# A change to a kernel

A Trainium2 kernel in raw Bass. Each change is traced through the code before it is run; then its result is given, and at the end why.

## The inputs

From the reference program:

~~~python
D_MODEL = 1024
BATCH = 1
SEQ = 256
DEPTH = 2
CTX_LEN = 256
GRID_W = 64
N_MOD = 9
D_FF = 2816
FFN_RES = 0.5
POOL_WIDTH = 256
POOL_WINDOWS = (2, 4, 8, 16)
POOL_GROUP = POOL_WIDTH // 4
DN_HEADS = 4
DN_DK = 64
DN_DV = 64
DN_CONV = 5
DN_CHUNK = 64
DN_QK = DN_HEADS * DN_DK
DN_VW = DN_HEADS * DN_DV
DN_CONV_CH = 2 * DN_QK + DN_VW
ATT_HEADS = 8
ATT_KV = 2
ATT_GROUP = ATT_HEADS // ATT_KV
ATT_HD = 64
ATT_BLOCK = 128
ROPE_BASE = 10000.0
N_BRANCH = 3
MIX_WIDTH = POOL_WIDTH + DN_VW + ATT_HEADS * ATT_HD
IN_SPLITS = (POOL_WIDTH, DN_CONV_CH, DN_VW, 4 * DN_HEADS,
             ATT_HEADS * ATT_HD, ATT_KV * ATT_HD, ATT_KV * ATT_HD, N_BRANCH * D_MODEL)
IN_COLS = POOL_WIDTH + DN_CONV_CH + DN_VW + 4 * DN_HEADS + ATT_HEADS * ATT_HD + 2 * ATT_KV * ATT_HD + N_BRANCH * D_MODEL
kernel_name = "hybrid_pool_deltanet_gqa_prefix_dit"
F32 = jnp.float32
_drawn_inputs = setup_inputs
def setup_inputs(seed: int = 0) -> dict:
    key = jax.random.key(seed)
    ks = iter(jax.random.split(key, 40))
    D = D_MODEL
    nrm = lambda shape, scale: jax.random.normal(next(ks), shape, F32) * scale
    gain = lambda shape: 1.0 + nrm(shape, 0.02)
    a_log = jnp.log(jax.random.uniform(next(ks), (DEPTH, 2, DN_HEADS), F32, 1.0, 16.0))
    dt = jnp.exp(jax.random.uniform(next(ks), (DEPTH, 2, DN_HEADS), F32, np.log(1e-3), np.log(1e-1)))
    dt_bias = dt + jnp.log(-jnp.expm1(-dt))
    w_branch = jnp.concatenate([nrm((DEPTH, POOL_WIDTH, D), POOL_WIDTH ** -0.5),
                                nrm((DEPTH, DN_VW, D), DN_VW ** -0.5),
                                nrm((DEPTH, ATT_HEADS * ATT_HD, D), (ATT_HEADS * ATT_HD) ** -0.5)], axis=1)
    return {
        "x": nrm((BATCH, SEQ, D), 1.0),
        "c": nrm((BATCH, D), 1.0),
        "ctx": nrm((BATCH, CTX_LEN, D), 1.0),
        "c_ctx": nrm((D,), 1.0),
        "w_ada": nrm((DEPTH, D, N_MOD * D), 0.5 * D ** -0.5),
        "b_ada": nrm((DEPTH, N_MOD * D), 0.02),
        "norm_ffn1": gain((DEPTH, D)),
        "w_ffn1_in": nrm((DEPTH, D, 2 * D_FF), D ** -0.5),
        "w_ffn1_out": nrm((DEPTH, D_FF, D), D_FF ** -0.5),
        "norm_mix": gain((DEPTH, D)),
        "w_in": nrm((DEPTH, D, IN_COLS), D ** -0.5),
        "pool_w": nrm((DEPTH, 4, POOL_GROUP, POOL_GROUP), POOL_GROUP ** -0.5),
        "pool_scale": gain((DEPTH, POOL_WIDTH)),
        "dn_conv": nrm((DEPTH, DN_CONV, DN_CONV_CH), DN_CONV ** -0.5),
        "dn_a_log": a_log,
        "dn_dt_bias": dt_bias,
        "dn_norm": gain((DEPTH, DN_DV)),
        "q_norm": gain((DEPTH, ATT_HD)),
        "k_norm": gain((DEPTH, ATT_HD)),
        "w_branch": w_branch,
        "w_out": nrm((DEPTH, D, D), D ** -0.5),
        "norm_ffn2": gain((DEPTH, D)),
        "w_ffn2_in": nrm((DEPTH, D, 2 * D_FF), D ** -0.5),
        "w_ffn2_out": nrm((DEPTH, D_FF, D), D_FF ** -0.5),
        "norm_final": gain((D,)),
    }
def setup_inputs(seed=0):
    import zlib
    import numpy as np
    out = dict(_drawn_inputs(seed))
    spreads = {}
    factors = {'norm_ffn1': 8.0,
     'norm_mix': 8.0,
     'pool_scale': 8.0,
     'dn_norm': 8.0,
     'q_norm': 8.0,
     'k_norm': 8.0,
     'norm_ffn2': 8.0,
     'norm_final': 2.794}
    for name, (base, spread) in spreads.items():
        noise = np.random.default_rng([zlib.crc32(name.encode()), seed]).standard_normal(out[name].shape)
        drawn = base * np.exp(spread * noise) if base else spread * noise
        out[name] = __import__('jax').numpy.asarray(drawn.astype(out[name].dtype))
    for name, factor in factors.items():
        out[name] = (out[name] * factor).astype(out[name].dtype)
    return out
~~~

## The kernel

This version passes the check below. Parts that the changes do not touch are left out, as marked.

~~~python
from contextlib import ExitStack
import numpy as np
import concourse.bass as bass
from concourse import mybir
F32 = mybir.dt.float32
F32R = mybir.dt.float32r
ACT = mybir.ActivationFunctionType
ALU = mybir.AluOpType
AXX = mybir.AxisListType.X
P = 128
D = 1024
KD = D // P
LAT, CTX = 256, 256
TOK = LAT + CTX
TT = TOK // P
DEPTH = 2
FF = 2816
KF = FF // P
GRID_W = 64
WINDOWS = (2, 4, 8, 16)
HEADS = 4
HD = 64
QH = 8
TAPS = 5
EPS = 1e-6
N_MOD = 9
ADA = N_MOD * KD
OFF_POOL, OFF_QKV, OFF_Z, OFF_BA, OFF_AQ, OFF_AK, OFF_AV, OFF_GATE = 0, 256, 1024, 1280, 1296, 1808, 1936, 2064
CHUNKS = ((0, 6), (6, 12), (12, 17), (17, 22))
N_FFN = 2 * KF + 4 * KD
N_PROJ = 16
N_MIX = N_PROJ + 4 * KD + KD
FFN_BASE = (0, N_FFN + N_MIX, 2 * N_FFN + N_MIX, 3 * N_FFN + 2 * N_MIX)
MIX_BASE = (N_FFN, 3 * N_FFN + N_MIX)
FFN_STAGE = (0, 2, 3, 5)
# ... lines 36 to 41 stand in the diff
ADA_FIRST = 2 * KD
ADA_REST = DEPTH * ADA - ADA_FIRST
ADA_ROUNDS = (KF + KD - 2, KF + 1, KF // 2 + 2)
ADA_BASE = (0, KF + KD - 2, 2 * KF + KD - 1)
assert 2 * sum(ADA_ROUNDS) == ADA_REST
V_ADA, V_N1, V_NM, V_N2, V_PS, V_CONV, V_DN, V_QN, V_KN = 0, 72, 80, 88, 96, 98, 128, 129, 130
N_VEC = 131
LEVELS = (16, 32, 64)
SUB = LEVELS[0]
QUAD = 2 * SUB
PREP_UNITS = ((6, 6), (5, 6))
SPREAD, PACKED = 5, 2
NAT = (4 * QH, 2 * QH)
N_GATE = 3 * KD
GATE_BLOCK, BRANCH_BLOCK = N_PROJ, N_PROJ + N_GATE
SUM_POINTS, NORM_POINTS, LAST_POINTS = 3, 9, 2
LAST_UNITS = (4, 6)
Y_ORDER = (0, 1, 4, 5, 6, 7, 2, 3)
Y_EARLY = 6
POOL_POINTS = (4, 2)
QKV_TILES = (2, 3, 4, 5, 0, 1)
PREP_POINTS = 4
SCAN_UNITS = ((1, 2, 0, 2, 0, 2, 0), (2, 3, 2, 3, 0, 3, 0))
SCAN_POINTS = len(SCAN_UNITS[0])
DELTA_POINTS = PREP_POINTS + 1 + SCAN_POINTS
NORM_ORDER = (4, 5, 6, 7, 8, 0, 1, 2, 3)
def gate_plan(l):
    units = [KD] * SUM_POINTS + [2] * NORM_POINTS + [2] * POOL_POINTS[l] + [(1, 2)[l]] * NAT[l]
    rest = N_GATE * KD - sum(units) - sum(LAST_UNITS) - 2 * sum(SCAN_UNITS[l])
    for w in range(2):
        n = rest * (w + 1) // 2 - rest * w // 2
        units += [PREP_UNITS[l][w]] * PREP_POINTS + [n - PREP_UNITS[l][w] * PREP_POINTS] + list(SCAN_UNITS[l])
    units += LAST_UNITS
    return [sum(units[:i]) for i in range(len(units) + 1)]
def gates_finished(l, p):
    if p < 0 or p + 1 >= len(gate_plan(l)):
        return range(0)
    return range(gate_plan(l)[p] // KD, gate_plan(l)[p + 1] // KD)
def pool_point(l, i):
    return SUM_POINTS + NORM_POINTS + i
def head_point(l, n):
    return pool_point(l, POOL_POINTS[l]) + n
def delta_point(l, w, i):
    return head_point(l, NAT[l]) + w * DELTA_POINTS + i
C_ID, C_SWAP, C_HEADS = 0, 128, 256
N_KEEP = 384
C_TRI, C_LV = N_KEEP, N_KEEP + 256
C_COS = C_LV + len(LEVELS) * 2 * 64
C_SIN = C_COS + LAT
C_MIN = C_SIN + LAT
C_LOW = C_MIN + 2 * P
C_HALF = C_LOW + SUB * SUB
N_CONST = N_KEEP + 2 * D
C_IDR = C_HALF + 8
assert C_IDR + P <= N_CONST
NEVER = -2.0 ** 100
def build_program(nc, a):
    with ExitStack() as ctx:
        def sb(name, shape, dt=F32, at=ctx):
            return at.enter_context(nc.sbuf_tensor(name, shape, dt))
        def sem(name):
            return ctx.enter_context(nc.semaphore(name))
        class Signal:
            def __init__(self, name, *per_layer):
                self.sem = sem(name)
                self.before = [sum(per_layer[:i]) for i in range(len(per_layer))]
            def at(self, layer, n):
                return self.before[layer] + n
        ones = sb("ones", [P, P])
        eps_col = sb("eps_col", [P, 1])
        one_col = sb("one_col", [P, 1])
        vecs = sb("vecs", [P, DEPTH, N_VEC])
        nfin = sb("nfin", [P, KD])
        c_in = sb("c_in", [P, KD, 2])
        c_act = sb("c_act", [P, KD, 2])
        ada_sum = sb("ada_sum", [P, 4])
        scale_first = sb("scale_first", [P, KD, 2])
        sb("pad_rows", [P, 8])
# ... lines 120 to 127 stand in the diff
        w_hi = sb("w_hi", [P, RING, KD * P], F32R)
        ada = sb("ada", [P, 2, KD * P])
        buf_a = sb("buf_a", [P, 2, TOK])
        buf_b = sb("buf_b", [P, 2, TOK])
        rms = sb("rms", [P, TOK])
        inv = sb("inv", [P, TOK])
        consts = sb("consts", [P, N_KEEP])
        with ExitStack() as s:
            c_wide = sb("c_wide", [P, 2, D], at=s)
        with ExitStack() as s:
            masks_r = sb("masks_r", [P, N_CONST - N_KEEP], F32R, at=s)
        ident_r = masks_r[:, C_IDR - N_KEEP:C_IDR - N_KEEP + P]
        masks = sb("masks", [P, N_CONST - N_KEEP])
        gate_sums = nc.dram_tensor("gate_sums", (DEPTH, N_GATE, P, TOK), F32, kind="Internal")
        mod_rest = sb("mod_rest", [P, ADA_REST // 2, 4])
        mod = sb("mod", [P, DEPTH, ADA, 2])
        gain = sb("gain", [P, DEPTH, 3, KD, 2])
        ident = consts[:, C_ID:C_ID + P]
        swap = consts[:, C_SWAP:C_SWAP + P]
        head_ones = consts[:, C_HEADS:C_HEADS + P]
        cos = masks[:, C_COS - N_KEEP:C_COS - N_KEEP + LAT]
        sin = masks[:, C_SIN - N_KEEP:C_SIN - N_KEEP + LAT]
        def tri(d):
            return masks[:, d * P:(d + 1) * P]
        low_mask = masks[:, C_LOW - N_KEEP:C_HALF - N_KEEP]
        def side_rows(z):
            return masks[:, C_HALF - N_KEEP + 2 + z:C_HALF - N_KEEP + 3 + z]
        def minus_rows(h, r):
            return masks[r, C_HALF - N_KEEP + 4 + h:C_HALF - N_KEEP + 5 + h]
        def half_rows(h, r):
            return masks[r, C_HALF - N_KEEP + 2 + h:C_HALF - N_KEEP + 3 + h]
        def mask_never(d):
            return masks_r[:, C_MIN - N_KEEP + d * P:C_MIN - N_KEEP + (d + 1) * P].rearrange(
                "p (o n) -> p o n", o=1).to_broadcast([P, 4, P])
        def mask_level(i):
            return masks[:, C_LV - N_KEEP + i * P:C_LV - N_KEEP + (i + 1) * P].rearrange(
                "p (z o n) -> p z o n", z=2, o=1).to_broadcast([P, 2, 4, 64])
        with ExitStack() as s:
            ada_first = sb("ada_first", [P, ADA_FIRST, KD * P], at=s)
# ... lines 167 to 174 stand in the diff
        qkvT = sb("qkvT", [P, 6, TOK], at=mixer)
        s = ExitStack()
        pre = sb("pre", [P, 2, 2, LAT + 4], at=s)
        conv = sb("conv", [P, 2, TOK], at=s)
        kT = sb("kT", [P, TOK], at=s)
        v_nat = sb("v_nat", [P, TT, P], at=s)
        pool_nat = sb("pool_nat", [P, TT, 2 * P], at=s)
        pool_mats = sb("pool_mats", [P, 2, 4, LAT], at=s)
        pooled = sb("pooled", [P, 2, 2, LAT], at=s)
        prob = sb("prob", [P, 2, TOK], at=s)
        probT = sb("probT", [P, 2, TOK], at=s)
        w_pool = sb("w_pool", [P, 2, HD], at=s)
        ba_rowsT = sb("ba_rowsT", [P, TOK], at=s)
        sb("pad_ba", [P, 2416], at=s)
        ba_raw = sb("ba_raw", [P, KD * P], at=s)
        ba_hi = sb("ba_hi", [P, KD * P], F32R, at=s)
        ba_lo = sb("ba_lo", [P, KD * P], F32R, at=s)
        s.close()
        s = ExitStack()
        k_nat = sb("k_nat", [P, TT, 2 * P], at=s)
        amT = sb("amT", [P, 16, P], at=s)
        tm = sb("tm", [P, 16, P], at=s)
        qkm = sb("qkm", [P, 16, P], at=s)
        q_dec = sb("q_dec", [P, 2, TOK], at=s)
        em = sb("em", [P, 2, 4, P], at=s)
        eg = sb("eg", [P, 2, 4, P], at=s)
        wT = sb("wT", [P, 2, TT, P], at=s)
        state = sb("state", [P, 2, 2, HD], at=s)
        vnew = sb("vnew", [P, 2, 2, HD], at=s)
        ba = sb("ba", [P, TT, 16], at=s)
        ba_rows = sb("ba_rows", [P, 16], at=s)
        beta = sb("beta", [P, TT, 8], at=s)
        beta_minus = sb("beta_minus", [P, TT, 8], at=s)
        gdt = sb("gdt", [P, TT, 8], at=s)
        g_abs = sb("g_abs", [P, TT, 8], at=s)
        g_log = sb("g_log", [P, TT, 8], at=s)
        neg_a = sb("neg_a", [P, 8], at=s)
        g_cum = sb("g_cum", [P, 2, TT, 4], at=s)
        g_exp = sb("g_exp", [P, 2, TT, 4], at=s)
        g_end = sb("g_end", [P, 2, TT, 4], at=s)
        g_state = sb("g_state", [P, 2, 2, TT], at=s)
        stat = sb("stat", [P, 2, 4], at=s)
        g_minus = sb("g_minus", [P, 2, TT, 4], at=s)
        sb("pad", [P, 104], at=s)
        um = sb("um", [P, 16, P], at=s)
        xm = sb("xm", [P, 16, HD], at=s)
        vd_nat = sb("vd_nat", [P, TT, 2 * P], at=s)
        y = sb("y", [P, KD, TOK], at=s)
        s.close()
        oT = qkvT[:, 4:6, :]
        ke = xm
        sub = xm[:, :, :].rearrange("p q n -> p (q n)")
        sub_pack, sub_sum, sub_t, sub_raw = sub[:, 0:512], sub[:, 0:256], sub[:, 256:512], sub[:, 512:1024]
        sub_part, sub_back = sub_raw, sub_raw
        quads = [slice(q * QUAD, (q + 1) * QUAD) for q in range(P // QUAD)]
        def packed(h, q):
            r = quads[q]
            out = []
            for e in range(2):
                c = q * QUAD + e * SUB
                to = sub_pack[r, :].rearrange("p (i z t e) -> p e z t i", z=2, t=8, e=2)[:, e, :, 4 * h:4 * h + 4, :]
                old = amT[r, 4 * h:4 * h + 4, c:c + SUB].rearrange("p (o t) n -> p o t n", o=1)
                out.append((to, old.to_broadcast([QUAD, 2, 4, SUB]), minus_rows(e, r)))
            return out
        def sub_halves(r0, rows, c0, cols, row_step=SUB, col_step=1):
            return bass.AP(xm, 2 * P + r0 * SUB + c0, [[8 * P, P], [(SUB + 1) * SUB // 2, 2], [row_step, rows], [col_step, cols]])
        def sub_terms(at, left):
            if left:
                return bass.AP(xm, at, [[8 * P, P], [SUB, SUB // 2], [0, SUB // 2], [1, SUB // 2]])
            return bass.AP(xm, at, [[8 * P, P], [0, SUB // 2], [1, SUB // 2], [SUB, SUB // 2]])
        def turned_back(q, h):
            r = quads[q]
            c = q * QUAD + h * SUB
            return (tm[r, :, c:c + SUB], sub_back[r, :].rearrange("p (x t h) -> p t x h", t=16, h=2)[:, :, :, h],
                    half_rows(h, r))
        def t_mat(d, q):
            return tm[:, 8 * (1 - d) + q, :]
        def t_old(b, q, n):
            return bass.AP(tm, q * P + b, [[16 * P, P], [8 * P - b, 2], [2 * b, n * 64 // b], [1, b]])
        def t_bank(d, h):
# ... lines 255 to 266 left out
        ps = ctx.enter_context(nc.psum_tensor("ps", [P, 8, 512], F32))
# ... lines 268 to 272 left out
        s_raw = [sem(f"raw_loaded{i}") for i in range(RING)]
# ... lines 274 to 434 left out
        def proj_bank(n):
            return n if n < RING else n % 2
# ... lines 437 to 459 left out
        def _(sp):
# ... lines 461 to 470 left out
            def load(j, b, src, cols=KD * P, wait=True):
                if wait:
                    sp.wait_ge(s_pe, b - RING + 1)
                sp.dma_start(raw[:, j, 0:cols], src).then_inc(s_raw[j], 16)
            def ffn(f):
# ... lines 476 to 481 left out
                with sp.Fori(1 if f == 0 else 0, KF // 2) as it:
                    up(it)
                with sp.Fori(0, KD) as i:
                    for j, (k0, k1) in enumerate(CHUNKS):
                        load(j, b0 + 2 * KF + 4 * i + j, a["w_down"][f, i, :, k0 * P:k1 * P], (k1 - k0) * P)
            def mix(l):
# ... lines 488 to 499 left out
                for n in range(RING):
# ... lines 501 to 508 left out
                for n in range(RING, N_PROJ):
                    load(n % RING, b0 + n, a["w_proj"][l, n])
                for g in range(N_GATE + 4):
                    src = a["w_gate"][l, g] if g < N_GATE else a["w_merge"][l, g - N_GATE]
                    load(g % RING, b0 + GATE_BLOCK + g, src)
# ... lines 514 to 518 left out
                for m in range(4, 2 * KD):
                    src = a["w_merge"][l, m] if m < KD else a["w_out"][l, m - KD]
                    load(m % RING, b0 + BRANCH_BLOCK + m, src)
# ... lines 522 to 534 left out
        def _(pool):
# ... lines 536 to 632 left out
            with pool.Fori(1, KF) as r:
                load_ada(r)
            for k in range(KD):
                if k < KD - 2:
                    load_ada(KF + k)
# ... lines 638 to 652 left out
        def _(act):
# ... lines 654 to 669 left out
            def cast(j, cols=KD * P):
                return act.activation(w_hi[:, j % RING, 0:cols], raw[:, j, 0:cols], ACT.Copy)
            def landed(j, base, it=0):
                act.wait_ge(s_raw[j], 16 * (base // RING + 1) + 16 * it)
            def norm(s, l, which, n):
# ... lines 675 to 698 left out
                for k in range(KD):
# ... lines 700 to 707 left out
                    act.activation(h_hi[:, k, 0:n], buf_b[:, k % 2, 0:n], ACT.Copy).then_inc(s_hhi, 1)
                    if k == KD - 3 and s in FFN_STAGE:
                        casts(2, 4)
            def split_norm(s, l, which):
# ... lines 712 to 732 left out
                def upper(p, k):
                    c = part_cols(s, p, TOK)
                    act.wait_ge(s_act, shifted[k])
                    act.activation(h_hi[:, k, c], norm_slot(k)[:, c], ACT.Copy).then_inc(s_hhi, 1)
# ... lines 737 to 759 left out
            def ffn(f):
                n = n_tok(f)
                b0, p0 = FFN_BASE[f], f * KF
                def finish(q, j):
# ... lines 764 to 766 left out
                    def upper():
                        act.wait_ge(s_mul, p0 + q + 1)
                        act.activation(a_hi[:, q, 0:n], buf_b[:, j, 0:n], ACT.Copy).then_inc(s_ahi, 1)
                    return silu, upper
                def pair(q, j, it=0):
                    silu, upper = finish(q - 1, 1 - j)
                    silu()
                    for m in range(2):
                        landed(2 * (1 - j) + m, b0 + RING, it)
# ... lines 776 to 778 left out
                def down(i, j):
                    k0, k1 = CHUNKS[j]
                    landed(j, b0 + 2 * KF, i)
# ... lines 782 to 784 left out
                with act.Fori(0, KF // 2 - 1) as it:
                    pair(2 * it + 1, 1, it)
                    pair(2 * it + 2, 0, it)
                silu, upper = finish(KF - 2, 0)
# ... lines 789 to 792 left out
                silu, upper = finish(KF - 1, 1)
# ... lines 794 to 797 left out
                with act.Fori(1, KD) as i:
                    for j in range(RING):
                        down(i, j)
            def mixer_act(l):
# ... lines 802 to 831 left out
                def block(n):
                    landed(n % RING, b0 + n - n % RING)
                    cast(n % RING).then_inc(s_hi, 1)
# ... lines 835 to 862 left out
                def y_upper(j):
                    k = Y_ORDER[j]
                    act.activation(a_hi[:, KD + k, 0:no], y[:, k, 0:no], ACT.Copy).then_inc(yhi.sem, 1)
                for n in range(N_PROJ + 3):
                    if n >= RING:
# ... lines 868 to 1038 left out
                for i in range(KD):
# ... lines 1040 to 1043 left out
                    act.activation(a_hi[:, i, 0:no], buf_b[:, 0, 0:no], ACT.Copy).then_inc(mhi.sem, 1)
# ... lines 1045 to 1060 left out
        def _(vec):
# ... lines 1062 to 1098 left out
            def norm(s, n, final=False):
# ... lines 1100 to 1122 left out
                for k in range(KD):
# ... lines 1124 to 1126 left out
                    vec.tensor_tensor(h_lo[:, k, 0:n], buf_b[:, k % 2, 0:n], h_hi[:, k, 0:n].bitcast(F32),
# ... lines 1128 to 1130 left out
            def split_norm(s):
# ... lines 1132 to 1164 left out
                def rest(p, k):
                    c = part_cols(s, p, TOK)
                    vec.wait_ge(s_hhi, KD * part(s, p) + k + 1)
                    vec.tensor_tensor(h_lo[:, k, c], norm_slot(k)[:, c], h_hi[:, k, c].bitcast(F32),
# ... lines 1169 to 1202 left out
            def lower(j, b, cols=KD * P):
                vec.wait_ge(s_hi, b + 1)
                vec.tensor_tensor(w_lo[:, j % RING, 0:cols], raw[:, j, 0:cols],
                                  w_hi[:, j % RING, 0:cols].bitcast(F32), ALU.subtract).then_inc(s_lo, 1)
# ... lines 1207 to 1212 left out
            def ffn(f):
                n, l, which = n_tok(f), f // 2, 2 * (f % 2)
                b0, p0 = FFN_BASE[f], f * KF
# ... lines 1216 to 1220 left out
                def hidden_lower(q, j):
                    vec.wait_ge(s_ahi, p0 + q + 1)
                    vec.tensor_tensor(a_lo[:, q, 0:n], buf_b[:, j, 0:n], a_hi[:, q, 0:n].bitcast(F32),
# ... lines 1224 to 1246 left out
                bd = b0 + 2 * KF
# ... lines 1248 to 1253 left out
                with vec.Fori(0, KF // 2 - 1) as it:
# ... lines 1255 to 1257 left out
                multiply(KF - 2, 0)
                if f < 3:
                    r = r0 + (KF - 2 if f < 2 else KF // 2 - 1)
                    modulate(r, 0)
                    modulate(r, 1)
                hidden_lower(KF - 2, 0)
                down(0, 1)
                multiply(KF - 1, 1)
                hidden_lower(KF - 1, 1)
                if f == 0:
                    modulations(0, 2, 3)
                if f < 2:
                    modulate(r0 + KF - 1, 0)
                    modulate(r0 + KF - 1, 1)
                down(0, 2)
                down(0, 3)
                if f == 0:
                    modulate(KF, 0)
                    modulate(KF, 1)
# ... lines 1277 to 1288 left out
                turn(0, 1, KF + 1 if f == 0 else ADA_BASE[1] + KF if f == 1 else ADA_BASE[2] + KF // 2 if f == 2 else None)
                with vec.Fori(1, KD // 2 - 1) as it:
                    turn(it, 0, KF + 2 * it if f == 0 else None)
                    turn(it, 1, KF + 2 * it + 1 if f == 0 else None)
                turn(KD // 2 - 1, 0, ADA_BASE[2] + KF // 2 + 1 if f == 2 else None)
# ... lines 1294 to 1299 left out
            def mixer_vec(l):
# ... lines 1301 to 1322 left out
                def gates(p):
                    for g in gates_finished(l, p - 1):
                        lower((g + 3) % RING, b0 + GATE_BLOCK + g + 3)
                for n in range(N_PROJ + 3):
                    if n >= RING:
                        lower(n % RING, b0 + n)
# ... lines 1329 to 1508 left out
                def y_lower(j):
                    k = Y_ORDER[j]
                    vec.wait_ge(yhi.sem, yhi.at(l, j + 1))
                    vec.tensor_tensor(a_lo[:, KD + k, 0:no], y[:, k, 0:no], a_hi[:, KD + k, 0:no].bitcast(F32),
                                      ALU.subtract).then_inc(ylo.sem, 1)
                for w in range(2):
# ... lines 1515 to 1528 left out
                    for i, b in enumerate(LEVELS):
# ... lines 1530 to 1539 left out
                        for n in late[i:i + 1]:
                            lower(n % RING, b0 + n)
# ... lines 1542 to 1607 left out
                for i in range(KD):
# ... lines 1609 to 1614 left out
                    lower((i + 3) % RING, bm + i + 3)
                    vec.wait_ge(mhi.sem, mhi.at(l, i + 1))
                    vec.tensor_tensor(a_lo[:, i, 0:no], buf_b[:, 0, 0:no], a_hi[:, i, 0:no].bitcast(F32),
                                      ALU.subtract).then_inc(mlo.sem, 1)
                bo = bm + KD
                for i in range(KD if l else SPLIT_OUT):
                    vec.wait_ge(s_pe, bo + i + 1)
                    add_to_x(i, 7 * i if i < 2 else 4 + i % 2, no, l, 1).then_inc(outd.sem, 1)
                    if i + 3 < KD:
                        lower((i + 3) % RING, bo + i + 3)
# ... lines 1625 to 1652 left out
        def _(pe):
# ... lines 1654 to 1717 left out
            def products(out, rows_hi, rows_lo, j, k, i, n, first, last):
                wh, wl = w_hi[:, j % RING, k * P:(k + 1) * P], w_lo[:, j % RING, k * P:(k + 1) * P]
                c = n if isinstance(n, slice) else slice(0, n)
                pe.matmul(out, wh, rows_hi[:, i, c], start=first, stop=False)
                pe.matmul(out, wh, rows_lo[:, i, c], start=False, stop=False)
                return pe.matmul(out, wl, rows_hi[:, i, c], start=False, stop=last)
            def dense(j, b, bank, n, hi=h_hi, lo=h_lo, at=0):
# ... lines 1725 to 1728 left out
            def first_four(s, b):
                lag = 3
                for p in range(2):
                    c = part_cols(s, p, TOK)
                    def product(m, k):
                        return products(ps[:, m, c], h_hi, h_lo, m, k, k, c, k == 0, k == KD - 1)
# ... lines 1735 to 1751 left out
                    for m in range(2, RING):
# ... lines 1753 to 1758 left out
                            ins.then_inc(s_pe, 1)
            def first_two(s, b, n):
                pe.wait_ge(s_lo, b + 2)
                for k in range(KD):
                    pe.wait_ge(s_h, KD * part(s) + k + 1)
                    for m in range(2):
                        ins = products(ps[:, m, 0:n], h_hi, h_lo, m, k, k, n, k == 0, k == KD - 1)
                        if k == KD - 1:
                            ins.then_inc(s_pe, 1)
            def ffn(f):
                n, s = n_tok(f), FFN_STAGE[f]
                b0, p0 = FFN_BASE[f], f * KF
                def up(q, j):
                    for m in range(2):
                        dense(2 * j + m, b0 + 2 * q + m, 2 * j + m, n).then_inc(s_pe, 1)
                if NORM_PARTS[s] == 2:
                    first_four(s, b0)
                else:
                    first_two(s, b0, n)
                    up(1, 1)
                with pe.Fori(1, KF // 2) as it:
                    for j in range(2):
                        pe.wait_ge(s_mul, p0 + 2 * it + j - 1)
                        up(2 * it + j, j)
                def down(it, j):
                    i = 2 * it + j
                    if not (f == 0 and isinstance(it, int)):
                        pe.wait_ge(s_down, KD * f + i - 1)
                    for m, (k0, k1) in enumerate(CHUNKS):
                        if isinstance(it, int) and i == 0:
                            pe.wait_ge(s_alo, p0 + k1)
                        pe.wait_ge(s_lo, b0 + 2 * KF + 4 * i + m + 1)
                        for k in range(k0, k1):
                            ins = products(ps[:, 4 + j, 0:n], a_hi, a_lo, m, k - k0, k, n, k == 0, k == KF - 1)
                        ins.then_inc(s_pe, 1)
                down(0, 0)
                down(0, 1)
                if f == 3:
                    with pe.Fori(1, KD // 2) as it:
                        down(it, 0)
                        down(it, 1)
                    return
                with pe.Fori(1, KD // 2 - 1) as it:
                    down(it, 0)
                    down(it, 1)
                i, s = KD - 1, (1, 3, 4)[f]
                bd = b0 + 2 * KF + 4 * i
                pe.wait_ge(s_down, KD * f + i - 2)
                for m, (k0, k1) in enumerate(CHUNKS):
                    pe.wait_ge(s_lo, bd - 4 + m + 1)
                    for k in range(k0, k1):
                        ins = products(ps[:, 4, :], a_hi, a_lo, m, k - k0, k, TOK, k == 0, k == KF - 1)
                    ins.then_inc(s_pe, 1)
                pe.wait_ge(s_down, KD * f + i - 1)
                c = part_cols(s, 0, TOK)
                for m, (k0, k1) in enumerate(CHUNKS):
                    pe.wait_ge(s_lo, bd + m + 1)
                    for k in range(k0, k1):
                        ins = products(ps[:, 5, c], a_hi, a_lo, m, k - k0, k, c, k == 0, k == KF - 1)
                ins.then_inc(s_half, 1)
                pe.wait_ge(s_down, KD * f + i)
                c = part_cols(s, 1, TOK)
                for m, (k0, k1) in enumerate(CHUNKS):
                    for k in range(k0, k1):
                        ins = products(ps[:, 4, c], a_hi, a_lo, m, k - k0, k, c, k == 0, k == KF - 1)
                        if k == 3:
                            part_sums(s, 0)
                        if k == 8:
                            part_spread(s, 0)
                    ins.then_inc(s_pe, 1)
            def mixer_pe(l):
                b0, no = MIX_BASE[l], (TOK, LAT)[l]
                first_four(MIX_STAGE[l], b0)
                def head_sum(i, n, bank):
                    pe.wait_ge(hsq.sem, hsq.at(l, i + 1))
                    for t in range(n // P):
                        c = root_cols(l, i) + 2 * t
                        ins = pe.matmul(ps[:, bank, c:c + 2], buf_a[:, i % 2, t * P:(t + 1) * P],
                                        head_ones[:, 0:P:HD], start=True, stop=True)
                    ins.then_inc(hsum.sem, 1)
                pe.wait_ge(bal.sem, bal.at(l, 1))
                for k in range(KD):
                    wh, wl = ba_hi[:, k * P:(k + 1) * P], ba_lo[:, k * P:(k + 1) * P]
                    pe.matmul(ps[:, 6, :], wh, h_hi[:, k, :], start=(k == 0), stop=False)
                    pe.matmul(ps[:, 6, :], wh, h_lo[:, k, :], start=False, stop=False)
                    ins = pe.matmul(ps[:, 6, :], wl, h_hi[:, k, :], start=False, stop=(k == KD - 1))
                ins.then_inc(bap.sem, 1)
                for n in range(RING, N_PROJ):
                    pe.wait_ge(evac.sem, evac.at(l, n - 1))
                    tok = conv_tok(l, n) if n < 6 else TOK if n < 8 else no
                    dense(n, b0 + n, proj_bank(n), tok).then_inc(s_pe, 1)
                    if 9 <= n < 12:
                        m = n - 2
                        pe.wait_ge(evac.sem, evac.at(l, m + 1))
                        for t in range((TOK if m == 7 else no) // P):
                            ins = pe.transpose(ps[:, m - 5, t * P:(t + 1) * P],
                                               channel_rows(m)[:, t * P:(t + 1) * P], ident)
                        ins.then_inc(tkt.sem, 1)
                    if n == 6:
                        pe.wait_ge(bat.sem, bat.at(l, 1))
                        for t in range(TT):
                            ins = pe.transpose(ps[:, 6, t * 16:(t + 1) * 16], ba_rowsT[0:16, t * P:(t + 1) * P],
                                               ident[0:16, 0:16])
                        ins.then_inc(bax.sem, 1)
                    if n >= 9:
                        head_sum(n - 9, norm_tok(l, n - 9), 5)
                def gates(p):
                    plan = gate_plan(l)
                    for c in range(plan[p], plan[p + 1]):
                        g, k = divmod(c, KD)
                        b = b0 + GATE_BLOCK + g
                        if k == 0:
                            pe.wait_ge(s_lo, b + 1)
                            if g >= 2:
                                pe.wait_ge(gev.sem, gev.at(l, g - 1))
                            else:
                                pe.wait_ge(bae.sem, bae.at(l, 1))
                        ins = products(ps[:, 6 + g % 2, 0:no], h_hi, h_lo, g, k, k, no, k == 0, k == KD - 1)
                        if k == KD - 1:
                            ins.then_inc(s_pe, 1)
                def spread(i, j, n):
                    if 4 <= j < 9:
                        pe.wait_ge(hn.sem, hn.at(l, j - 3))
                    for t in range(n // P):
                        c = root_cols(l, i) + 2 * t
                        for e in range(2):
                            ins = pe.matmul(ps[e * HD:(e + 1) * HD, spread_bank(j), t * P:(t + 1) * P],
                                            inv[:, c + e:c + e + 1].to_broadcast([P, HD]), ident, start=True, stop=True)
                    ins.then_inc(hbc.sem, 1)
                def rotate(i):
                    pe.wait_ge(hn.sem, hn.at(l, i - 3))
                    if i >= 6:
                        pe.wait_ge(rop.sem, rop.at(l, i - 5))
                    src = kT[:, 0:LAT] if i == 4 else y[:, i - 1, 0:LAT]
                    pe.matmul(ps[:, 2 + i % 2, 0:LAT], swap, src, start=True, stop=True).then_inc(swp.sem, 1)
                pe.wait_ge(s_mask, 16 * (l + 1))
                gates(0)
                head_sum(7, no, 5)
                gates(1)
                head_sum(8, no, 5)
                gates(2)
                pe.wait_ge(evac.sem, evac.at(l, N_PROJ))
                pe.wait_ge(tke.sem, tke.at(l, 3))
                pe.wait_ge(hin.sem, hin.at(l, 1))
                for j, i in enumerate(NORM_ORDER):
                    spread(i, j, norm_tok(l, i))
                    if 1 <= j <= 5:
                        rotate(NORM_ORDER[j - 1])
                    gates(SUM_POINTS + j)
                pe.wait_ge(s_pm, 32 * (l + 1))
                pe.wait_ge(hn.sem, hn.at(l, 8))
                for s in range(no // LAT):
                    if s:
                        pe.wait_ge(pl2.sem, pl2.at(l, s))
                    for g in range(4):
                        r = slice((g % 2) * HD, (g % 2 + 1) * HD)
                        for kt in range(2):
                            ins = pe.matmul(ps[r, 4, (g // 2) * LAT:(g // 2 + 1) * LAT],
                                            pool_nat[:, 2 * s + kt, g * HD:(g + 1) * HD], pool_mats[:, kt, g, :],
                                            start=(kt == 0), stop=(kt == 1))
                    ins.then_inc(pl1.sem, 1)
                    gates(pool_point(l, 2 * s))
                    pe.wait_ge(pl2.sem, pl2.at(l, s + 1))
                    if s:
                        pe.wait_ge(pl4.sem, pl4.at(l, s))
                    for g in range(4):
                        r = slice((g % 2) * HD, (g % 2 + 1) * HD)
                        ins = pe.matmul(ps[r, 5, (g // 2) * LAT:(g // 2 + 1) * LAT], w_pool[r, g // 2, :],
                                        pooled[r, s, g // 2, :], start=True, stop=True)
# ... lines 1928 to 2117 left out
                def branch(i, k0, k1):
                    bank = 3 * (i % 2) + (0 if k0 < 2 else 1 if k0 < 4 else 2)
                    for k in range(k0, k1):
                        ins = products(ps[:, bank, 0:no], a_hi, a_lo, i, k, KD + k, no, k == k0, k == k1 - 1)
# ... lines 2122 to 2145 left out
                for i in range(2):
                    pe.wait_ge(s_lo, bo + i + 1)
                    for k in range(KD - 1):
                        products(ps[:, 7 * i, 0:no], a_hi, a_lo, i, k, k, no, k == 0, False)
                pe.wait_ge(mlo.sem, mlo.at(l, KD))
                for i in range(2):
                    products(ps[:, 7 * i, 0:no], a_hi, a_lo, i, KD - 1, KD - 1, no, False, True).then_inc(s_pe, 1)
                for i in range(2, KD if l else SPLIT_OUT):
                    pe.wait_ge(outd.sem, outd.at(l, i - 1))
                    dense(i, bo + i, 4 + i % 2, no, a_hi, a_lo).then_inc(s_pe, 1)
                if l:
                    return
                for p in range(2):
                    c = part_cols(2, p, TOK)
                    for i in range(SPLIT_OUT, KD):
# ... lines 2161 to 2166 left out
                        for k in range(KD):
                            ins = products(ps[:, out_bank(i, p), c], a_hi, a_lo, i, k, k, c, k == 0, k == KD - 1)
# ... lines 2169 to 2223 left out
def lay_out(v):
# ... lines 2225 to 2236 left out
    for l in range(DEPTH):
        for n in ("1", "2"):
            u = blocks(v[f"w_ffn{n}_in"][l])
            ups.append(np.stack([u[:KF], u[KF:]], 1).reshape(2 * KF, P, KD * P))
# ... lines 2241 to 2280 left out
    got = run_bass_kernel_spmd(nc, [arrays], core_ids=[0]).results[0]["out_y"]
    return np.ascontiguousarray(np.asarray(got).transpose(2, 1, 0).reshape(1, LAT, D))
~~~

## The check

Each version is built for the chip and then run in the instruction-level simulator with its race detector on. The run must end, and the outputs must be finite and agree with the reference within bounds. A version can fail by a data race, a semaphore race, a deadlock, NaN or inf, wrong values, a read of memory that it has not written, or a refusal by the build. The simulator fills memory that was never written with NaN and refuses most reads of bytes that still belong to an earlier tile.

## Change 1, to the kernel above

~~~diff
--- before.py
+++ after.py
@@ -36,6 +36,7 @@
 MIX_STAGE = (1, 4)
 STAGE_BASE = (FFN_BASE[0], MIX_BASE[0], FFN_BASE[1], FFN_BASE[2], MIX_BASE[1], FFN_BASE[3])
 RING = 4
+H_GAP, A_GAP = 16, 4
 SPLIT_STAGES = (1, 2, 3, 4)
 NORM_PARTS = (1, 2, 2, 2, 2, 1, 1)
 SPLIT_OUT = 5
@@ -120,8 +121,8 @@
         x = sb("x", [P, KD, TOK])
         with ExitStack() as s:
             gate_in = sb("gate_in", [P, 4, 3, TOK], at=s)
-        h_hi = sb("h_hi", [P, KD, TOK], F32R)
-        h_lo = sb("h_lo", [P, KD, TOK], F32R)
+        h_hi = sb("h_hi", [P, KD, TOK + H_GAP], F32R)
+        h_lo = sb("h_lo", [P, KD, TOK + H_GAP], F32R)
         with ExitStack() as s:
             raw = sb("raw", [P, RING, KD * P], at=s)
         w_lo = sb("w_lo", [P, RING, KD * P], F32R)
@@ -167,8 +168,8 @@
             ada_rows = sb("ada_rows", [P, 2, TOK], at=s)
             first_sq = sb("first_sq", [P, KD, TOK], at=s)
         with ExitStack() as s:
-            a_hi = sb("a_hi", [P, KF, TOK], F32R, at=s)
-            a_lo = sb("a_lo", [P, KF, TOK], F32R, at=s)
+            a_hi = sb("a_hi", [P, KF, TOK + A_GAP], F32R, at=s)
+            a_lo = sb("a_lo", [P, KF, TOK + A_GAP], F32R, at=s)
         with ExitStack() as s:
             out_t = sb("out_t", [P, KD, LAT], at=s)
         mixer = ctx.enter_context(ExitStack())
~~~

### Trace

1. The hunks, in order.
 - Hunk 1 adds the constants `H_GAP, A_GAP = 16, 4`.
 - Hunk 2 widens `h_hi` and `h_lo` from [P, 8, 512] to [P, 8, 528]. They share space with `gate_in`, and everything after them moves.
 - Hunk 3 widens `a_hi` and `a_lo` from [P, 22, 512] to [P, 22, 516]. They share space with `ada_first`, `out_t` and the mixer tensors.
 - No bank, semaphore, wait or instruction changes.

2. Does the kernel still fit? In bytes per partition:
 - The small tensors through `pad_rows` take about 1.9 KB and `x` takes 16384.
 - `h_hi` and `h_lo` go from 32768 to 2·8·528·4 = 33792.
 - `w_lo` and `w_hi` take 32768; `raw` lies under `w_lo`.
 - `ada` takes 8192, the two bufs 8192, `rms` and `inv` 4096, `consts` 1536, `masks` 8192, and `mod_rest`, `mod` and `gain` 2560.
 - The subtotal was about 116600 and is now about 117624.

 The overlay region needs the largest of three scopes: 86016 for `ada_first` and its neighbours, 2·22·516·4 = 90816 for `a_hi` and `a_lo`, and the mixer's second scope.

3. The mixer scope, from its start:
 - `qkvT` to 12288, `k_nat` 16384, `amT` 24576, `tm` 32768, `qkm` 40960, `q_dec` 45056.
 - `em` 49152, `eg` 53248, `wT` 57344, and the small tensors with `pad` to 61408.
 - `um` 69600, `xm` 73696, `vd_nat` 77792, `y` 94176.

 So the mixer sets the maximum and `A_GAP` adds nothing to it. The total is about 211800. The Trainium skill's SBUF page gives 224 KiB less 16 KiB of scratch, 212992. About 1.1 KB is left, so the build has room on the printed allocations.

4. Are the new strides legal operands? `products` takes `rows_hi[:, i, c]` with c at most 512 columns, so every matmul operand is one dense run. A row starts at 2112·i bytes in `h_hi` and 2064·i in `a_hi`, both multiples of 4. Output columns and banks do not move. This closes.

5. Are the gap columns read without being written? The printed writes include `h_hi[:, k, 0:n]`, `h_lo[:, k, c]`, `a_hi[:, q, 0:n]` and `a_lo[:, q, 0:n]`. The reads in `products` end at n or at c.stop, at most 512. No printed read touches columns 512 to 527, nor 512 to 515 in the a tensors.

6. Does `gate_in` still lie inside dead h space? It takes 4·3·512·4 = 24576 bytes. It used to cover `h_hi` and `h_lo` rows 0 to 3; now it covers `h_hi` (16896) and 7680 bytes of `h_lo`, again rows 0 to 3 (row 3 ends its data at 8384). Each gate group reads all eight h rows (`k in divmod(c, KD)`), so the space is free only after the last group, whatever the stride. The waiting lines for `gate_in` are left out.

7. FFN over the first scope: `a_hi` row 0 is written only after up-projections that need the whole first norm, hence `ada_first` and `first_sq`. The regions overlapped widely before, and the moved row boundaries add no early user among the printed lines. `out_t` takes 8192 bytes under `a_hi` rows 0 to 3; its writes follow the final norm of x, after all down products.

8. `ba_raw` starts at 61440 and `ba_lo` ends at 73728. In the old `a_lo` these were rows 8 to 13. In the new one, based at 45408, they are rows 7 to 13: (61440−45408)/2064 = 7.8. `ba_raw` and `ba_hi` still fall inside chunk (6, 12), which spans 57792 to 70176. A load ordered by that chunk's last read stays ordered. The load's own wait is left out.

9. `y_upper` writes `a_hi[:, KD + k, 0:no]` over mixer tensors. Old rows 8 to 15 were exactly `amT` and `tm`, 16384 to 32768. New row 15 spans 30960 to 33008 for no = 512, so it reaches `qkm[:, 0, 0:60]`. Row 9 reaches `amT[:, 8, 0:36]`. In layer 1, no = 256 and row 15 ends at 31984. If the six early uppers ran beside the scan while `qkm` is live, this would be a race.

10. Does the matching lower suggest when they run? Old `a_lo` rows 12 to 15 covered nearly all of `xm` (`ke`) and `vd_nat`, and rows 8 and 9 covered `um`. Those are delta tensors, which points to lowers placed after their last reads. It does not prove that for the uppers, since the waits around `y_upper` are left out.

11. `y_lower` for k = 7 now ends at 45408+30960+2048 = 78416, inside `y[:, 0, 0:156]`; before, it reached 8 columns. `Y_ORDER` puts k = 0 first, and its lower waits for `yhi`, so ACT has read row 0. VectorE's read of row 0 comes five lowers earlier. Later reads of `y` by other engines are not printed.

12. Merged rows 0 to 7 end at 16496 in `a_hi` and 61904 in `a_lo`, over dead delta tensors.

13. Weighing: space, shapes and printed reads close. The riskiest new access is `a_hi` row 15 over `qkm`, with no printed line closing it; the lowers' footprint on `ke` and `vd_nat` makes a later placement likelier. The forecast is a pass, with a data race as the main alternative.

Verdict before the run: it passes the check (chance of passing: 66 in 100).

### Result

The version was refused by the build.

~~~text
AssertionError: matmul output free dimension mismatch: expected 528 (rhs free dimension), but got 512
  line 2281, in kernel: build_program(nc, aps)
  line 1653, in build_program: @block.tensor
  line 2178, in _: mixer_pe(0)
  line 1843, in mixer_pe: pe.matmul(ps[:, 6, :], wh, h_hi[:, k, :], start=(k == 0), stop=False)
~~~

## Trying a fix

The message rejects `pe.matmul(ps[:, 6, :], wh, h_hi[:, k, :], start=(k == 0), stop=False)` in `mixer_pe(0)`: 528 is the free dimension of the moving operand, 512 that of the output bank. Hunk 2 made an `h_hi` row TOK + H_GAP = 512 + 16 = 528 columns, and the bare colon takes all of them, while `ps[:, 6, :]` is still 512 wide. Step 4 of the trace looked only at `products`, whose slice `c` ends at 512 or earlier. The two following matmuls name `h_lo[:, k, :]` and `h_hi[:, k, :]` and carry the same slip. With the gap kept, a repair has to limit all three reads to the TOK data columns. Widening the output is no option, since a bank holds 512 fp32, and the gap columns have no printed writer. No other printed use of h or a rows takes a bare colon.

~~~diff
--- before.py
+++ after.py
@@ -1841,7 +1841,7 @@
                 for k in range(KD):
                     wh, wl = ba_hi[:, k * P:(k + 1) * P], ba_lo[:, k * P:(k + 1) * P]
-                    pe.matmul(ps[:, 6, :], wh, h_hi[:, k, :], start=(k == 0), stop=False)
-                    pe.matmul(ps[:, 6, :], wh, h_lo[:, k, :], start=False, stop=False)
-                    ins = pe.matmul(ps[:, 6, :], wl, h_hi[:, k, :], start=False, stop=(k == KD - 1))
+                    pe.matmul(ps[:, 6, :], wh, h_hi[:, k, 0:TOK], start=(k == 0), stop=False)
+                    pe.matmul(ps[:, 6, :], wh, h_lo[:, k, 0:TOK], start=False, stop=False)
+                    ins = pe.matmul(ps[:, 6, :], wl, h_hi[:, k, 0:TOK], start=False, stop=(k == KD - 1))
                 ins.then_inc(bap.sem, 1)
                 for n in range(RING, N_PROJ):
~~~

With `0:TOK` each of the three operands has 512 columns, matches the bank and leaves the gap unread. No space, count or wait changes. The build had already passed the allocations and the blocks before `@block.tensor`. What remains is a bare slice in a left-out tensor line, or a race that the refusal hid, such as `a_hi` row 15 over `qkm`. A pass is the likelier end. Chance of passing: 71 in 100.

The patched version failed with a data race.

~~~text
RaceCondition: Single-core race (core 0)
READ(qkm) without proper synchronization with prior op WRITE(a_hi) which is Activation instruction #473, but this READ is only synchronized with Activation instructions through #469.
Prior Instruction I-2142 : ACT Activation out=[dt.float32r@a_hi_set+7740:[[11352, 128], [1, 512]]] in=[dt.float32@y_set+3584:[[4096, 128], [1, 512]], 0, 1, 0] func=ActivationFunctionType.Copy  update:S[y_hi_ready]++1
Current Instruction I-10076 :  PE Matmult out=[dt.float32@ps_set+2560:[[4096, 64], [1, 128]]] in=[dt.float32@qkm_set:[[2048, 128], [1, 128]], dt.float32@vnew_set:[[256, 128], [1, 64]]] start_tensor_calc=False stop_tensor_calc=True tile_size=(128, 64) tile_position=(0, 0) 
~~~

### A second try, on top of the first

The first fault is gone; a race that the refusal hid now shows. ACT #473 writes `a_hi_set+7740`; 7740/516 = 15, and its source `y_set+3584` is 7·512, so this is `y_upper` for k = 7. PE's `qkm_set` read, with `vnew`, is synchronized with ACT only through #469. Hunk 3 causes it: with A_GAP = 4, row 15 starts at byte 30960 and ends at 33008, while `qkm` starts at 32768. Sixty columns overlap, as step 9 of the trace computed. With rows of 512 columns the row ended exactly there. A repair must put `qkm` at or beyond 33008 while the upper stays early. A pad of 64 columns before it gives 33024. Taking 64 columns off `pad` keeps `um`, `xm`, `vd_nat` and `y` in place.

~~~diff
--- before.py
+++ after.py
@@ -196,4 +196,5 @@
         amT = sb("amT", [P, 16, P], at=s)
         tm = sb("tm", [P, 16, P], at=s)
+        sb("pad_qkm", [P, 64], at=s)
         qkm = sb("qkm", [P, 16, P], at=s)
         q_dec = sb("q_dec", [P, 2, TOK], at=s)
@@ -217,5 +218,5 @@
         stat = sb("stat", [P, 2, 4], at=s)
         g_minus = sb("g_minus", [P, 2, TT, 4], at=s)
-        sb("pad", [P, 104], at=s)
+        sb("pad", [P, 40], at=s)
         um = sb("um", [P, 16, P], at=s)
         xm = sb("xm", [P, 16, HD], at=s)
~~~

Rows 8 to 15 of `a_hi` now end 16 bytes before `qkm`, and the space total is unchanged. The 256-byte shift lets `qkm` reach `prob`, `q_dec` reach `probT` and `em` reach `w_pool`. Those writes likely follow the last head, because `em` already lay over both `prob` and `probT`. Row 9 still covers 36 columns of `amT[:, 8]`, likely dead once `tm` may be overwritten. A pass is likelier than another race. Chance of passing: 68 in 100.

The patched version passed the check.

The check now passes, so 64 columns before `qkm` cure the race for it. The patched version was not run on a chip. All three hunks stay and no order is added. The forecast guessed at left-out lines for `prob`, `probT`, `w_pool` and `amT`; the check reported nothing there. "A repair must put `qkm` at or beyond 33008 while the upper stays early" is too strong: `qkm` placed wholly below row 8 of `a_hi` would also be clear of that write.

## Why change 1 failed

Two rules decide the case. First, outside DoubleRow the build wants a matmul's output and moving operand to have the same free size; the message supplies this rule. The TensorE page of the Trainium skill also limits a moving operand to 512 columns. A bare `:` takes the allocated row, and before the change these three matmuls were right only because that row was `TOK` wide.

Second, one engine's read and another engine's write of the same bytes need a wait between them, as the overview page of the Trainium skill says of unsynchronised access. No such wait orders the early uppers against all of the scan's reads of `qkm`. Before the change none was needed for them: rows 8 to 15 of `a_hi` lay exactly over `amT` and `tm`, so the layout alone protected `qkm`. A wider row removes that protection without touching any instruction. The pad restores it, with the gap of `a_hi` kept.

On a chip. The build refuses this version, so no program exists and nothing reaches a chip.

The trace in hindsight. Step 4 went wrong. It generalised from `products` to "every matmul operand is one dense run". Step 5 repeated this: "No printed read touches columns 512 to 527". The three direct matmuls in `mixer_pe` are printed, and no step visited them. Their bare slices would have shown both the size mismatch and a read of gap columns that no printed line writes. Step 13 carried the error into the verdict with "space, shapes and printed reads close".

Step 9 found the second fault: its arithmetic for row 15 over `qkm` and its condition, uppers running beside the scan, are what the race report shows. Step 10 argued from the lowers' footprint toward a later placement. It admitted that this proves nothing for the uppers, and the run shows that it does not carry over to them. Step 13 nevertheless leaned on it, while it kept a data race as the main alternative.

Step 10 also says that old `a_lo` rows 8 and 9 covered `um`. They lay over only about its first half, and it took rows 8 to 11 to cover nearly all of it; this does not bear on the result.

The wider overlap of `a_lo` with `y` in step 11 is still there in the patched version, and the check reported nothing on it.

To carry over. When a change pads the last dimension of a buffer, search for every slice of that buffer ending in a bare `:` and compare its new size with the other operands. Checking the helper that most readers use is not enough. Where the buffer shares space, recompute which tensors each wider row now reaches, and treat each new overlap as a possible race until an order between the two uses is found.
